# A change to a kernel

A Trainium2 kernel in raw Bass. Each change is traced through the code before it is run; then its result is given, and at the end why.

## The inputs

From the reference program:

~~~python
D_MODEL = 1024
BATCH = 1
SEQ = 512
DEPTH = 2
SSD_D_INNER = D_MODEL
SSD_HEADDIM = 64
SSD_HEADS = SSD_D_INNER // SSD_HEADDIM
SSD_GROUPS = 2
SSD_STATE = 128
SSD_CONV = 5
SSD_CHUNK = 128
MLSTM_D = D_MODEL
MLSTM_HEADS = 8
MLSTM_HEADDIM = MLSTM_D // MLSTM_HEADS
MLSTM_CHUNK = 128
GLA_HEADS = 4
GLA_DK = D_MODEL // 2
GLA_DV = D_MODEL
GLA_HEAD_DK = GLA_DK // GLA_HEADS
GLA_HEAD_DV = GLA_DV // GLA_HEADS
GLA_RANK = 16
GLA_TAU = 16.0
GLA_CHUNK = 64
FFN_DIM = 11 * D_MODEL // 4
FFN_CONV = 3
NORM_EPS = 1e-6
SSD_XBC = SSD_D_INNER + 2 * SSD_GROUPS * SSD_STATE
L0_SPLITS = (SSD_D_INNER, SSD_XBC, 2 * SSD_HEADS, MLSTM_D, MLSTM_D, MLSTM_D, MLSTM_D, 4 * MLSTM_HEADS)
L0_IN = sum(L0_SPLITS)
L0_MIX = SSD_D_INNER + MLSTM_D
L1_SPLITS = (GLA_DK, GLA_DK, GLA_DV, GLA_DV, 2 * GLA_RANK)
L1_IN = sum(L1_SPLITS)
N_EVEN_LAYERS = (DEPTH + 1) // 2
N_ODD_LAYERS = DEPTH // 2
DEPTH_2 = 1
N_HEADS_A = 8
N_KV_HEADS_A = 2
HEAD_DIM_A = 64
IDX_HEADS = 8
IDX_DIM = 64
def setup_inputs(seed=0):
    out = dict(first_inputs(seed))
    for name, value in second_inputs(seed + 1).items():
        if name != "x":
            out[name + "_2"] = value
    return out
def setup_inputs(seed=0):
    import zlib
    import numpy as np
    out = dict(_drawn_inputs(seed))
    spreads = {}
    factors = {'ab_ig_bias': 4.478,
     'g_mix_2': 3.355,
     'b_gate_2': 8.0,
     'g_qa_2': 7.997,
     'g_ka_2': 8.0,
     'g_idx_k_2': 6.44,
     'conv_b_2': 21.535,
     'ln_g_2': 13.498,
     'ln_b_2': 35.763,
     'g_mem_2': 8.0,
     'g_qm_2': 8.0,
     'g_km_2': 8.0,
     'b_rg_2': 64.0,
     'b_re_2': 54.226,
     'g_ffn_2': 5.93}
    for name, (base, spread) in spreads.items():
        noise = np.random.default_rng([zlib.crc32(name.encode()), seed]).standard_normal(out[name].shape)
        drawn = base * np.exp(spread * noise) if base else spread * noise
        out[name] = jnp.asarray(drawn.astype(out[name].dtype))
    for name, factor in factors.items():
        out[name] = (out[name] * factor).astype(out[name].dtype)
    return out
~~~

## The kernel

This version passes the check below. Parts that the changes do not touch are left out, as marked.

~~~python
from contextlib import ExitStack
import numpy as np
import concourse.bass as bass
from concourse import mybir
F32 = mybir.dt.float32
F32R = mybir.dt.float32r
U32 = mybir.dt.uint32
I32 = mybir.dt.int32
ALU = mybir.AluOpType
ACT = mybir.ActivationFunctionType
AX = mybir.AxisListType
P = 128
T = 512
NT = T // P
D = 1024
KD = D // P
BANK = 512
# ... lines 18 to 24 left out
ML_H, ML_D = 8, 128
# ... lines 26 to 44 left out
NE, EPG, NG, EF = 32, 8, 4, 256
# ... lines 46 to 57 left out
        self.sem, self.base = sem, 0
# ... lines 59 to 74 left out
    def sb(name, shape, dt=F32, to=ctx):
        seen[name] = seen.get(name, 0) + 1
        name = name if seen[name] == 1 else f"{name}_{seen[name]}"
        return to.enter_context(nc.sbuf_tensor(name, shape, dt))
# ... lines 79 to 81 left out
    k.ps = ctx.enter_context(nc.psum_tensor("ps", [P, NBANKS, BANK], F32))
# ... lines 83 to 85 left out
    k.ident = sb("ident", [P, P])
# ... lines 87 to 100 left out
    k.sgated, k.ssquared, k.ssummed = signal("head_gated"), signal("head_squared"), signal("head_summed")
# ... lines 102 to 106 left out
    k.turned_read = signal("turned_read")
    k.norm_ready = signal("norm_ready")
    k.x_ready = signal("x_ready")
    k.w_hi_ready, k.w_lo_ready, k.h_hi_ready, k.h_lo_ready, k.products = (
        signal(name) for name in ("w_hi_ready", "w_lo_ready", "h_hi_ready", "h_lo_ready", "products"))
# ... lines 112 to 114 left out
    k.va = signal("step_va")
# ... lines 116 to 120 left out
    k.sb = signal("step_sb")
# ... lines 122 to 164 left out
    k.b, at, bplan = {}, 0, []
# ... lines 166 to 176 left out
    k.later = bplan + [(rows[r:r + ap.shape[0], g, :], ap) for g, r, ap in plan if g > 0]
# ... lines 178 to 301 left out
def project(k, jobs, src=None, tiles=NT, after=(), cold=False, vector=None, scalar=None, load=None, split=True, depth=PIECES, held=None, fresh=True, fill=0):
# ... lines 303 to 310 left out
    for j, (w, layout, _) in enumerate(jobs):
        first, cols = len(accs), w.shape[1]
        count = tiles if layout == "tm" else -(-cols // P)
# ... lines 314 to 357 left out
        block = own.enter_context(nc.Block(no_gpsimd_drain=True))
# ... lines 359 to 464 left out
def project_out(k, lhs, tiles, w, gain, next_gain, after=(), scratch=None, x_back=None, router=None):
# ... lines 466 to 491 left out
    with ExitStack() as own:
# ... lines 493 to 495 left out
        block = own.enter_context(nc.Block(no_gpsimd_drain=True))
# ... lines 497 to 519 left out
        def _(pe):
            def tile(n, t):
                for half in range(2):
                    last = product(nc, k.ps[:, 2 * t + half, :], [h[:, n % ROWS_HELD, t * P:(t + 1) * P] for h in (l_hi, l_lo)],
                                   [h[:, n % ROWS_HELD, half * BANK:(half + 1) * BANK] for h in (w_hi, w_lo)], n == 0, n == tiles - 1,
                                   skip_group_check=True)
# ... lines 526 to 540 left out
            def logits(t):
                pe.wait_ge(*k.turned_read(t + 1))
                for c in range(KD):
                    if c == NT:
                        pe.wait_ge(*router.turned_late(t + 1))
                    last = nc.tensor.matmul(router.logits(t), k.h[:, c, t * P:(t + 1) * P], router.weights[:, c, :], start=(c == 0), stop=(c == KD - 1),
                                            skip_group_check=True)
# ... lines 548 to 767 left out
class Stream:
    def __init__(self, k, jobs, banks, h_hi, h_lo, w_hi, w_lo, depth):
# ... lines 770 to 772 left out
        self.after, self.done = [], []
# ... lines 774 to 784 left out
        count = 0
# ... lines 786 to 842 left out
def front(k, g, keep, b, xn):
# ... lines 844 to 905 left out
    with nc.Block(no_gpsimd_drain=True) as block:
# ... lines 907 to 934 left out
        def _(pe):
# ... lines 936 to 966 left out
            def scores():
                pe.wait_ge(*conv_ready(XT))
                pe.wait_ge(*x_read(4))
                for grp in range(2):
                    for c in range(NT):
                        last = nc.tensor.matmul(k.ps[:, 6 + grp, chunk(c)], b.bc[:, grp, chunk(c)], b.bc[:, 2 + grp, chunk(c)], start=True, stop=True,
                                                skip_group_check=True)
# ... lines 974 to 993 left out
            def mixed(n):
                c, grp, d, hg = unit(n)
                pe.wait_ge(*w_ready(n + 1))
                pe.wait_ge(*xdt_ready(n // 2 + 1))
                if n == 0:
                    pe.wait_ge(*st_upd(6))
                elif n % 4 == 0:
                    pe.wait_ge(*y_free(n // 4))
                for j in range(4):
                    at = slice((hg * 4 + j) * SSD_P, (hg * 4 + j + 1) * SSD_P)
                    last = nc.tensor.matmul(k.ps[:, 6, at], b.wt[:, n % 2, chunk(j)], b.xdt[:, 2 * grp + d, at], start=(n % 4 == 0 and j == 0), stop=(n % 4 == 3),
                                            skip_group_check=True)
                last.then_inc(y_done.sem, 1)
            def carried(q, which):
# ... lines 1008 to 1010 left out
                before = sum(len(ways(m // 2)) for m in range(q)) + which
# ... lines 1012 to 1070 left out
        def _(act):
# ... lines 1072 to 1077 left out
            def evacuate(a):
                j, n = a // 4, a % 4
                act.wait_ge(*k.products(1 + st.done[a]))
                func, scale = ACT.Copy, 1.0
                if spilled(a):
# ... lines 1083 to 1087 left out
                    if j < 5:
                        scale = ML_D ** -0.5
# ... lines 1090 to 1164 left out
        def _(dve):
# ... lines 1166 to 1287 left out
            def carried(q, which):
# ... lines 1289 to 1291 left out
                before = sum(len(ways(m // 2)) for m in range(q)) + which
# ... lines 1293 to 1789 left out
    for at, layout in ((K0, "cm"), (V0, "tm"), (Z0, "tm"), (Q0, "cm"), (O0, "tm")):
# ... lines 1791 to 1793 left out
    nc, A, sb = k.nc, k.A, k.alloc
# ... lines 1795 to 1895 left out
    for half in range(2):
# ... lines 1897 to 1904 left out
def ffn(k, layer, gain, next_gain, after):
# ... lines 1906 to 1920 left out
        at = 2 * i + (s + half * FT)
# ... lines 1922 to 1927 left out
        sem, base = signal(0)
        engine.wait_ge(sem, i * per + (base + more))
    def up_part(which, s, half):
        at = (4 * s + 2 * which + half) * KD * P
# ... lines 1932 to 1935 left out
        at = [0, 4 * D, 7 * D, 10 * D, 13 * D][n % ROWS_HELD]
# ... lines 1937 to 1949 left out
    with ExitStack() as own:
# ... lines 1951 to 1955 left out
        block = own.enter_context(nc.Block(no_gpsimd_drain=True))
# ... lines 1957 to 2032 left out
        def _(act):
# ... lines 2034 to 2037 left out
            def finish(i, s, ahead, down=()):
                wait(act, k.products, i, 2, s + 1)
                for half in range(2):
                    last = nc.scalar.activation(ybuf[:, s, half, :], bank(s, half), ACT.Identity, bias=column(bias, i, s, half),
                                                scale=column(tap1, i, s, half))
# ... lines 2043 to 2176 left out
def gla_stream(k, jobs, b):
# ... lines 2178 to 2211 left out
    with nc.Block(no_gpsimd_drain=True) as block:
# ... lines 2213 to 2248 left out
        def _(pe):
# ... lines 2250 to 2278 left out
            def scores(h):
# ... lines 2280 to 2284 left out
                for d in range(2):
                    for t in range(NT):
                        last = nc.tensor.matmul(k.ps[:, 4 + d, tok(t)], b.kd[:, tile(d, h), tok(t)], b.q_in[:, tile(d, h), tok(t)], start=True, stop=True,
                                                skip_group_check=True)
# ... lines 2289 to 2552 left out
    nc, A, sb = k.nc, k.A, k.alloc
# ... lines 2554 to 2595 left out
    A.at, M.at = 0, NT * A.heads
# ... lines 2597 to 2599 left out
        at = kind.at + t * kind.heads + h
# ... lines 2601 to 2740 left out
    half = HD // 2
    for t in range(0, NT, 2):
        turns = []
        for h0, n, at in ((0, QK_HEADS, QA0), (QK_HEADS, NIDX + 1, QI0)):
# ... lines 2745 to 2765 left out
    for x, heads, _, at in groups:
# ... lines 2767 to 2773 left out
    for x, heads, gain, at in groups:
        nc.vector.reciprocal(per_head_stat(k, 2, at, heads), per_head_stat(k, 1, at, heads))
    dve.drain()
    for x, heads, gain, at in groups:
# ... lines 2778 to 2780 left out
    for x, heads, gain, at in groups:
# ... lines 2782 to 2888 left out
    for step in range(TOPK // 8):
# ... lines 2890 to 2966 left out
def merge(k, branches, weights, gates, tmp, after, held):
    nc = k.nc
    NB = len(branches)
# ... lines 2970 to 2982 left out
    with ExitStack() as own:
# ... lines 2984 to 2989 left out
        block = own.enter_context(nc.Block(no_gpsimd_drain=True))
# ... lines 2991 to 3047 left out
        def _(act):
            for p, (b, c) in enumerate(pieces):
# ... lines 3050 to 3054 left out
                nc.scalar.copy(w_hi[:, p % PIECES, :], raw(p)).then_inc(k.w_hi_ready.sem, 1)
# ... lines 3056 to 3072 left out
def mixers2(k, next_gain, after, router):
    nc, A, sb = k.nc, k.A, k.alloc
# ... lines 3075 to 3078 left out
        at = GATE_BIAS + b * KD + half * NT
        return lambda j, acc: (dst[:, half * NT + j, :], 1.0, ACT.Sigmoid, k.pcol[:, 5, at + j:at + j + 1])
    with ExitStack() as c:
# ... lines 3082 to 3091 left out
        va = k.pcol[:, 1:1 + NT, :]
# ... lines 3093 to 3100 left out
        with ExitStack() as e:
# ... lines 3102 to 3146 left out
            def roots(n, at, to, width):
                def run(act):
                    act.wait_ge(*k.mean_ready(n))
                    nc.scalar.activation(k.stat[:, 1, at:to], k.stat[:, 0, at:to], ACT.Sqrt, bias=k.eps[:, 0:1], scale=1.0 / width).then_inc(k.root_ready.sem, 1)
# ... lines 3151 to 3179 left out
        causal.heads, causal.width, causal.scale, causal.out = NQ, HD, HD ** -0.5, o_tm
# ... lines 3181 to 3185 left out
        memory.heads, memory.width, memory.scale, memory.out = MH, MD, MD ** -0.5, score
# ... lines 3187 to 3194 left out
        products = u[:, :, :].rearrange("p a b -> p (a b)")[:, 0:2 * D].rearrange("p (n d) -> p n d", n=2)
        merge(k, [oa, gate, om], brw, gates, products, wo, held)
    project_out(k, lambda n: gates[0][:, n, :], KD, A["w_o_2"][0], None, next_gain, after=after, scratch=k.ytmp, router=router)
SLOTS = 2 * T
ROWS = 96
MOST = -(-T // ROWS)
NB = 2 * -(-(NE + SLOTS // ROWS) // 2)
MORE = NB - NE
# ... lines 3203 to 3207 left out
STATIC, STATIC_ROWS = 4, 8
# ... lines 3209 to 3213 left out
def of_choice(s):
    return slice(s * NT, (s + 1) * NT)
def along(ap, shape):
    return spread(ap.rearrange("p (a o) -> p a o", o=1), shape)
def across(ap, shape):
    return spread(ap.rearrange("p (o b) -> p o b", o=1), shape)
def number(k, r, pool):
    def count(out, pattern, base, each=0):
        return k.nc.gpsimd.iota(out, pattern, base=base, channel_multiplier=each, allow_small_or_imprecise_dtypes=True)
    count(r.desc[:, :], [[-1, NE]], NE).then_inc(r.falling.sem, 1)
    count(r.token_id[:, :], [[0, 2], [P, NT]], -NO_TOKEN, 1)
    count(r.slot[:, :], [[1, RUNS], [RUNS, RUN]], 1)
    count(r.limits[:, :], [[ROWS, MOST - 1]], ROWS)
    count(r.beyond[:, :], [[1, MORE]], 0)
# ... lines 3228 to 3233 stand in the diff
    nc = k.nc
    n = NG + NE
    def first(out, values, top, w):
        for t in range(NT):
# ... lines 3238 to 3248 left out
    nc.vector.tensor_reduce(r.top_g[:, :, :], r.gl[:, :, :], AX.X, ALU.max).then_inc(r.group_found.sem, 1)
# ... lines 3250 to 3259 left out
    first(r.one[:, of_choice(0), :], r.el, r.top1, NE).then_inc(r.chosen.sem, 1)
# ... lines 3261 to 3265 left out
    first(r.one[:, of_choice(1), :], r.el, r.top2, NE).then_inc(r.chosen.sem, 1)
def slots(k, r, dve):
# ... lines 3268 to 3275 left out
    for s in range(2):
        nc.vector.tensor_tensor(r.is_slot[:, of_choice(s), :], across(r.slot, [P, NT, ROWS]), along(r.rank[:, of_choice(s)], [P, NT, ROWS]),
                                ALU.is_equal).then_inc(r.slotted.sem, 1)
    dve.wait_ge(*r.tokens_found(1))
    nc.vector.tensor_scalar(r.token[0:ROWS, 0:NE], k.ps[0:ROWS, 6, 0:NE], float(NO_TOKEN), None, ALU.add).then_inc(r.tokens_read.sem, 1)
def layout(k, r, dve):
# ... lines 3282 to 3290 left out
    nc.vector.tensor_tensor(r.pairs[:, :], r.evens[:, :], spread(r.end[:, NE - 1:NE], [P, MORE // 2]), ALU.is_lt)
    nc.vector.scalar_tensor_tensor(out=r.start[:, :], in0=r.end[:, :], scalar=float(NE - 1), in1=r.blocks[:, :], op0=ALU.add, op1=ALU.subtract)
    dve.drain()
    nc.vector.tensor_reduce(r.more[:, :, :], r.ended[:, :, :], AX.X, ALU.add)
# ... lines 3295 to 3301 stand in the diff
    nc = k.nc
    dve.wait_ge(*r.gathered_ends(1))
    shape = [P, 2 * NT, MOST - 1]
    nc.vector.tensor_tensor(r.over_one[:, :, :], along(r.rank, shape), across(r.limits, shape), ALU.is_gt)
# ... lines 3306 to 3319 left out
def slots_beyond(k, r, dve):
    nc = k.nc
    shape = [P, 2 * NT, ROWS]
    nc.vector.tensor_tensor(r.is_slot[:, :, :], across(r.slot, shape), along(r.rank, shape), ALU.is_equal)
    shape = [P, 2 * NT, MORE]
# ... lines 3325 to 3327 left out
    nc.vector.tensor_tensor(r.result_of_block[:, :, :], r.is_block[:, :, :], along(r.result_id, shape), ALU.mult).then_inc(r.slotted.sem, 1)
def shares_of_blocks(k, r, dve):
# ... lines 3330 to 3337 left out
    dve.drain()
    nc.vector.reciprocal(r.share1[:, :, :], r.below[:, :, :])
    dve.drain()
# ... lines 3341 to 3358 stand in the diff
    return n * times + more
def experts(k, r, rows_dram, rows_stored, y_dram, up, dn, picked, out, e):
    nc, A = k.nc, k.A
    wu = up_rows(A["w_up_2"][0])
    wd = A["w_down_2"][0].rearrange("e (t p) n -> e p t n", p=P)
    XB, UB, YB, HB = 0, 2, 4, 6
    MIXED = (2, 6, 0, 4)
# ... lines 3366 to 3368 left out
    def early(n, before):
        return not isinstance(n, tuple) and n < before
    def pair(n, per):
        return n[0] * per + (n[1] // 2 + 1) * per if isinstance(n, tuple) else (n // 2 + 1) * per
    def pairs_before(n):
        return n[0] * 16 + 16 * (n[1] // 2) if isinstance(n, tuple) else 16 * (n // 2)
    def pair_before_last(queue):
        return queue.value_load(r.before_last[0:1, 0:1], min_val=NE // 2 - 2, max_val=NB // 2 - 2)
    def each_block(engine, before, step, after=None, static=STATIC):
        for n in range(static):
            step(n)
            if after is not None:
                after(n)
        with engine.Fori(static // 2, NB // 2 - 1) as i:
            with engine.If(i <= before):
                step((i, 0, NB))
                step((i, 1, NB))
        step((before, 2, 4))
        step((before, 3, 4))
    def later(n, d):
        return (n[0], n[1] + d, n[2]) if isinstance(n, tuple) else n + d
    def last_but_one(n):
        return isinstance(n, tuple) and n[1:] == (2, 4)
# ... lines 3392 to 3396 left out
        half = first // NT
# ... lines 3398 to 3400 left out
    with nc.Block(no_gpsimd_drain=True) as block:
        @block.sync
        def _(sp):
# ... lines 3404 to 3411 left out
            def step(n):
                more = inside(n, 2)
                if more:
                    expert = expert_of(later(n, 2))
                    sp.wait_ge(e.up_split, at_block(n, SPLITS, SPLITS))
                    load_up(later(n, 2), expert, SPLIT_ROWS, e.up_loaded)
                if more:
                    sp.wait_ge(e.whole_done, at_block(n, 1, 1))
                    load_up(later(n, 2), expert, WHOLE_ROWS, e.whole_loaded)
                    sp.wait_ge(e.down_split, at_block(n, 1, 1))
                    load_down(later(n, 2), expert)
# ... lines 3423 to 3425 left out
            before = pair_before_last(nc.sync)
            each_block(sp, before, step)
            for t in range(NT):
                if t % 2 == 0:
                    sp.wait_ge(*r.ring_free(t // 2 + 1))
# ... lines 3431 to 3433 left out
            for t in range(NT):
                sp.wait_ge(*r.combined(t + 1))
# ... lines 3436 to 3438 left out
        def _(pool):
# ... lines 3440 to 3442 left out
            def step(n):
                s = side(n)
                if not early(n, 2):
                    pool.wait_ge(e.turned, at_block(n, 1, -1))
                if not isinstance(n, tuple):
                    gather(n, r.token[0:ROWS, n:n + 1])
                    return
                nc.gpsimd.tensor_copy(e.slot_token[0:ROWS, s:s + 1], r.token[0:ROWS, bass.ds(at_block(n), 1)])
                pool.drain()
                gather(n, e.slot_token[0:ROWS, s:s + 1])
            def scatter(n, index):
                nc.gpsimd.indirect_dma_start(y_dram, bass.IndirectOffsetOnAxis(ap=index, axis=0), e.y[0:ROWS, side(n), :], None, bounds_check=2 * T - 1, oob_is_err=False)\
                    .then_inc(e.y_stored[side(n)], 16)
            def hand_out(n):
                s = side(n)
                pool.wait_ge(e.y_ready, at_block(n, 1, 1))
                if not isinstance(n, tuple):
                    scatter(n, r.result[0:ROWS, n:n + 1])
                    return
# ... lines 3462 to 3480 stand in the diff
            def after(n):
                if n == 3:
                    pool.wait_ge(*r.placed(1))
                    nc.gpsimd.tensor_tensor(r.start[:, :], r.start[:, :], r.own[:, :], ALU.subtract)
                    for s in range(2):
                        nc.gpsimd.tensor_tensor(r.in_own[:, of_choice(s), :], r.one[:, of_choice(s), :], across(r.own, [P, NT, NE]), ALU.mult)
                    pool.drain()
                    for s in range(2):
                        last = nc.gpsimd.tensor_tensor(r.in_ahead[:, of_choice(s), :], r.one[:, of_choice(s), :], across(r.start, [P, NT, NE]), ALU.mult)
                    last.then_inc(r.gathered_ends.sem, 1)
                if n == STATIC_ROWS - 1:
                    pool.wait_ge(*r.tokens_read(2))
            number(k, r, pool)
            pool.wait_ge(*r.group_found(1))
            nc.gpsimd.tensor_tensor(r.ex[:, :, :], r.gl[:, :, :], spread(r.top_g[:, :, :], [P, NT, NG]), ALU.subtract).then_inc(r.below_top.sem, 1)
            for s in range(2):
                pool.wait_ge(*r.chosen(s + 1))
                nc.gpsimd.tensor_tensor(r.token_of[:, of_choice(s), :], r.one[:, of_choice(s), :], along(r.token_id[:, 0:NT], [P, NT, NE]), ALU.mult).then_inc(r.marked.sem, 1)
            nc.gpsimd.tensor_tensor(r.share2[:, :, :], r.top2[:, :, :], r.top1[:, :, :], ALU.subtract).then_inc(r.below_top.sem, 1)
            nc.gpsimd.tensor_tensor(r.result_of[:, :, :], r.one[:, of_choice(1), :], along(r.result_id[:, of_choice(1)], [P, NT, NE]), ALU.mult).then_inc(r.marked.sem, 1)
            pool.wait_ge(*rows_stored(16 * NT))
            pool.wait_ge(*r.tokens_read(1))
# ... lines 3503 to 3510 stand in the diff
        def _(pe):
            def turn_rows(n):
                s = side(n)
                pe.wait_ge(e.gathered[s], pair(n, 16))
                if not early(n, 1):
                    pe.wait_ge(e.x_ready, at_block(n))
# ... lines 3517 to 3519 left out
            def first(n):
                s = side(n)
                out = k.ps[0:ROWS, UB + s, :]
                pe.wait_ge(e.x_ready, at_block(n, 1, 1))
                pe.wait_ge(e.whole_loaded[s], pair(n, 16))
                if not early(n, 2):
                    pe.wait_ge(e.hidden, at_block(n, 1, -1))
# ... lines 3527 to 3529 left out
                for q in range(SPLITS):
                    pe.wait_ge(e.up_split, at_block(n, SPLITS, q + 1))
# ... lines 3532 to 3534 left out
            def turn_hidden(n):
                s = side(n)
                pe.wait_ge(e.hidden, at_block(n, 1, 1))
                if not early(n, 1):
                    pe.wait_ge(e.hid_split, at_block(n))
                for j in range(FTE):
                    last = nc.tensor.transpose(turned_hidden()[:, j * ROWS:(j + 1) * ROWS], e.hid[0:ROWS, s, j * P:(j + 1) * P], k.ident[0:ROWS, 0:ROWS])
                last.then_inc(e.hid_turned, 1)
            def second(n):
                s = side(n)
                pe.wait_ge(e.down_split, at_block(n, 1, 1))
                pe.wait_ge(e.hid_split, at_block(n, 1, 1))
                if not early(n, 1):
                    pe.wait_ge(e.y_ready, at_block(n))
                for half in range(2):
                    for j in range(FTE):
                        last = product(nc, k.ps[0:ROWS, YB + half, :], [h[:, s, j * ROWS:(j + 1) * ROWS] for h in (e.hid_hi, e.hid_lo)],
                                       [w[:, s, j, half * BANK:(half + 1) * BANK] for w in (e.dn_hi, e.dn_lo)], j == 0, j == FTE - 1)
                last.then_inc(e.down_done, 1)
# ... lines 3554 to 3566 stand in the diff
                nc.tensor.matmul(upto, r.tri[:, :], one.rearrange("p t e -> p (t e)"), start=(s == 0), stop=False, skip_group_check=True)
                for b in range(NT - 1):
                    last = nc.tensor.matmul(upto[:, (b + 1) * NE:].rearrange("p (t e) -> p t e", e=NE), r.ones[:, :], spread(one[:, b:b + 1, :], [P, NT - 1 - b, NE]),
# ... lines 3570 to 3588 left out
            def results(out, early, late):
                for t in range(2 * NT):
                    last = nc.tensor.matmul(out, r.is_slot[:, t, :], early[:, t, :] if t < NT else late[:, t - NT, :], start=(t == 0), stop=(t == 2 * NT - 1), skip_group_check=True)
                last.then_inc(r.results_found.sem, 1)
            def after(n):
# ... lines 3594 to 3610 stand in the diff
            ranks(0)
            counts(0)
            fill_wait(k, NBANKS - 1, 1)
            ranks(1)
# ... lines 3615 to 3622 left out
            first(0)
            turn_rows(1)
            pe.wait_ge(*r.placed(1))
            before = pair_before_last(nc.tensor)
# ... lines 3627 to 3640 stand in the diff
                s = side(n)
                if q == 0:
                    act.wait_ge(e.up_loaded[s], pair(n, 16))
                if not early(n, 1):
                    act.wait_ge(e.up_done, at_block(n, SPLITS, q + 1 - SPLITS))
                nc.scalar.copy(e.up_hi[:, 2 * q:2 * q + 2, :], up[s][:, 2 * q:2 * q + 2, :]).then_inc(e.up_cast, 1)
            def split_x(n):
                s = side(n)
                act.wait_ge(e.turned, at_block(n, 1, 1))
                if not early(n, 2):
                    act.wait_ge(e.up_done, at_block(n, SPLITS, -SPLITS))
# ... lines 3652 to 3654 left out
            def silu(n):
                s = side(n)
                act.wait_ge(e.up_done, at_block(n, SPLITS, SPLITS))
                if not early(n, 2):
                    act.wait_ge(e.hidden, at_block(n, 1, -1))
                nc.scalar.activation(e.silu[0:ROWS, s, :], k.ps[0:ROWS, UB + s, 0:EF], ACT.Silu).then_inc(e.silu_ready, 1)
            def split_hidden(n):
                s = side(n)
                act.wait_ge(e.hid_turned, at_block(n, 1, 1))
                if not early(n, 2):
                    act.wait_ge(e.down_done, at_block(n, 1, -1))
                nc.scalar.copy(e.hid_hi[:, s, :], turned_hidden()).then_inc(e.hid_cast, 1)
            def split_down(n):
                s = side(n)
                act.wait_ge(e.down_loaded[s], pair(n, 16))
                if not early(n, 2):
                    act.wait_ge(e.down_done, at_block(n, 1, -1))
                for j in range(FTE):
                    nc.scalar.copy(e.dn_hi[:, s, j, :], dn[s][:, j, :]).then_inc(e.down_cast, 1)
            def result(n):
                s = side(n)
                act.wait_ge(e.down_done, at_block(n, 1, 1))
                if not early(n, 2):
                    act.wait_ge(e.y_stored[s], pairs_before(n))
# ... lines 3679 to 3684 stand in the diff
                if inside(n, 2):
                    split_up(later(n, 2), 0)
# ... lines 3687 to 3701 stand in the diff
                    act.wait_ge(*r.results_found(2))
                    nc.scalar.activation(r.token[0:ROWS, NE:NB], k.ps[0:ROWS, NBANKS - 1, 0:MORE], ACT.Copy, bias=float(NO_TOKEN))
                    nc.scalar.activation(r.result[0:ROWS, NE:NB], k.ps[0:ROWS, NBANKS - 1, MORE:2 * MORE], ACT.Copy, bias=float(NO_TOKEN)).then_inc(r.tokens_read.sem, 1)
            nc.scalar.copy(r.tri[:, :], k.tri[0][:, :]).then_inc(r.rounded.sem, 1)
# ... lines 3706 to 3712 left out
            nc.scalar.copy(r.count[:, :], k.ps[:, 2, 0:NE]).then_inc(r.counted.sem, 1)
# ... lines 3714 to 3717 left out
            before = pair_before_last(nc.scalar)
# ... lines 3719 to 3726 left out
        def _(dve):
            def split_up(n, q):
                s = side(n)
                dve.wait_ge(e.up_cast, at_block(n, SPLITS, q + 1))
                rest(nc.vector, e.up_lo[:, 2 * q:2 * q + 2, :], up[s][:, 2 * q:2 * q + 2, :], e.up_hi[:, 2 * q:2 * q + 2, :]).then_inc(e.up_split, 1)
            def columns(n):
                s = side(n)
                dve.wait_ge(e.turned, at_block(n, 1, 1))
                if not early(n, 2):
                    dve.wait_ge(e.up_done, at_block(n, SPLITS, -SPLITS))
                dve.wait_ge(e.x_cast, at_block(n, 1, 1))
# ... lines 3738 to 3741 left out
            def gated(n):
                s = side(n)
                dve.wait_ge(e.silu_ready, at_block(n, 1, 1))
                if not early(n, 2):
                    dve.wait_ge(e.hid_turned, at_block(n, 1, -1))
                nc.vector.tensor_tensor(e.hid[0:ROWS, s, :], e.silu[0:ROWS, s, :], k.ps[0:ROWS, UB + s, EF:2 * EF], ALU.mult).then_inc(e.hidden, 1)
            def split_hidden(n):
                s = side(n)
                dve.wait_ge(e.hid_cast, at_block(n, 1, 1))
                rest(nc.vector, e.hid_lo[:, s, :], turned_hidden(), e.hid_hi[:, s, :]).then_inc(e.hid_split, 1)
            def split_down(n):
                s = side(n)
                for j in range(FTE):
                    dve.wait_ge(e.down_cast, at_block(n, FTE, j + 1))
                    last = rest(nc.vector, e.dn_lo[:, s, j, :], dn[s][:, j, :], e.dn_hi[:, s, j, :])
                last.then_inc(e.down_split, 1)
            def step(n):
                if inside(n, 1):
                    split_down(later(n, 1))
                if inside(n, 2):
# ... lines 3762 to 3770 stand in the diff
                if inside(n, 1):
                    split_hidden(later(n, 1))
            def after(n):
                if n == 1:
                    blocks_of_choices(k, r, dve)
                if n == 2:
# ... lines 3777 to 3784 stand in the diff
                    dve.drain()
            def add_mixed(t):
                dve.wait_ge(*r.mixed(t + 1))
                nc.vector.tensor_tensor(k.x[:, t, :], k.x[:, t, :], k.ps[:, MIXED[t]:MIXED[t] + 2, :].rearrange("p a b -> p (a b)"), ALU.add).then_inc(r.combined.sem, 1)
# ... lines 3789 to 3794 left out
            dve.wait_ge(*r.results_found(1))
            nc.vector.tensor_scalar(r.result[0:ROWS, 0:NE], k.ps[0:ROWS, 5, 0:NE], float(NO_TOKEN), None, ALU.add).then_inc(r.results_read.sem, 1)
# ... lines 3797 to 3799 left out
            gated(0)
            columns(1)
            split_up(1, 2)
            dve.wait_ge(*r.placed(1))
# ... lines 3804 to 3813 stand in the diff
    return k.gpost[:, 0:KD * (NG + NE)].rearrange("p (t n) -> p t n", t=KD)
def open_moe(k):
    e = Kernel()
    e.weights, e.weights_loaded = router_place(k), k.weights_loaded
# ... lines 3818 to 3838 left out
def moe(k, e, out):
    nc, sb = k.nc, k.alloc
    with ExitStack() as c:
        r = Kernel()
        r.bias_at, r.logits_ready = k.router_bias_at, e.logits_ready
        r.gl, r.el, r.ex, r.others, r.fall, r.top_g, r.top1, r.top2, r.highest, r.below = (
            sb("moe_" + name, [P, NT, w], to=c) for name, w in (("group_logits", NG), ("logits", NE), ("ex", NG), ("others", NG), ("fall", NE), ("top_g", 1), ("top1", 1),
                                                                ("top2", 1), ("highest", 1), ("below", 1)))
        r.one, r.token_of, r.is_slot, r.token_of_block = (
# ... lines 3848 to 3856 stand in the diff
        r.pick, r.in_own, r.in_ahead, r.is_block = (
            sb("moe_" + name, [P, 2 * NT, w], to=c) for name, w in (("pick", NE), ("in_own", NE), ("in_ahead", NE), ("is_block", MORE)))
        r.over_one = sb("moe_over_one", [P, 2 * NT, MOST - 1], to=c)
# ... lines 3860 to 3862 left out
        r.desc, r.own, r.slot, r.limits, r.beyond, r.evens, r.count, r.blocks, r.end, r.start, r.pairs, r.more_pairs, r.bar = (
            sb("moe_" + name, [P, w], to=c) for name, w in (("falling", NE), ("own", NE), ("slot", ROWS), ("limits", MOST - 1), ("beyond", MORE), ("evens", MORE // 2),
                                                            ("count", NE), ("blocks", NE), ("block_end", NE), ("block_start", NE), ("pairs", MORE // 2),
                                                            ("more_pairs", 1), ("bar", 1)))
# ... lines 3867 to 3879 stand in the diff
        e.x_whole = sb("expert_x_whole", [P, 2, WHOLE, ROWS], to=c)
        e.up_hi, e.up_lo = (sb("expert_up_" + name, [P, KD - WHOLE, BANK], F32R, c) for name in ("hi", "lo"))
        flat_h = k.h[:, :, :].rearrange("p c t -> p (c t)")
        e.silu, e.hid = (flat_h[:, n * 2 * EF:(n + 1) * 2 * EF].rearrange("p (s f) -> p s f", s=2) for n in range(2))
        e.dn_hi, e.dn_lo = (sb("expert_down_" + name, [P, 2, FTE, D], F32R, c) for name in ("hi", "lo"))
        e.hid_hi, e.hid_lo = (sb("expert_hid_" + name, [P, 2, FTE * ROWS], F32R, c) for name in ("hi", "lo"))
        e.slot_token, e.slot_result = (sb("expert_slot_" + name, [P, 2], I32, to=c) for name in ("token", "result"))
        e.down_loaded, e.gathered, e.y_stored = ([k.new_count(f"{name}{s}").sem for s in range(2)] for name in ("expert_down_loaded", "rows_gathered", "y_stored"))
# ... lines 3888 to 3890 left out
        e.down_cast, e.down_split, e.hid_cast, e.hid_split, e.down_done, e.y_ready = (
            k.new_count(name).sem for name in ("down_cast", "down_split", "hidden_cast", "hidden_split", "down_done", "y_ready"))
# ... lines 3893 to 3910 left out
    half = HD // 2
# ... lines 3912 to 3928 left out
~~~

## The check

Each version is built for the chip and then run in the instruction-level simulator with its race detector on. The run must end, and the outputs must be finite and agree with the reference within bounds. A version can fail by a data race, a semaphore race, a deadlock, NaN or inf, wrong values, a read of memory that it has not written, or a refusal by the build. The simulator fills memory that was never written with NaN and refuses most reads of bytes that still belong to an earlier tile.

## Change 1, to the kernel above

~~~diff
--- before.py
+++ after.py
@@ -3228,6 +3228,7 @@
     count(r.evens[:, :], [[2, MORE // 2]], 0)
     count(r.own[:, :], [[1, NE]], 0)
     count(r.result_id[:, :], [[T, 2], [P, NT]], -NO_TOKEN, 1)
+    count(r.ids[:, :], [[1, T]], 0)
     count(r.expert[:, 0:NE], [[1, NE]], 0).then_inc(r.numbered.sem, 1)
     pool.drain()
 def choices(k, r, dve):
@@ -3295,7 +3296,8 @@
     nc.vector.tensor_reduce(r.more_pairs[:, :], r.pairs[:, :], AX.X, ALU.add)
     dve.drain()
     nc.vector.tensor_scalar(r.expert[:, NE:NB], r.more[:, :, 0], float(NE - 1), None, ALU.min)
-    nc.vector.tensor_scalar(r.before_last[:, :], r.more_pairs[:, :], float(NE // 2 - 2), None, ALU.add)
+    for n in range(2):
+        nc.vector.tensor_scalar(r.before_last[:, n:n + 1], r.more_pairs[:, :], float(NE // 2 - 2 - 2 * n), None, ALU.add)
     dve.drain()
     nc.vector.sem_inc(r.placed.sem, 1)
 def blocks_of_choices(k, r, dve):
@@ -3341,18 +3343,12 @@
     nc.vector.tensor_tensor(r.share2[:, :, :], r.share2[:, :, :], r.share1[:, :, :], ALU.mult)
     dve.drain()
     shares = r.shares[:, :, 0]
-    for out, block, relation in ((r.share_of_last[:, 0, :], 0, ALU.is_equal), (r.share_of_last[:, 1, :], 1, ALU.is_equal), (r.share_before[:, :], 0, ALU.is_lt)):
+    for out, block, relation in ((r.share_of_last[:, :, 0], 0, ALU.is_equal), (r.share_of_last[:, :, 1], 1, ALU.is_equal), (r.share_before[:, :], 0, ALU.is_lt)):
         nc.vector.scalar_tensor_tensor(out=out, in0=r.block[:, :], scalar=r.last[:, block:block + 1], in1=shares, op0=relation, op1=ALU.mult)
     dve.drain()
-def slots_of_last(k, r, dve):
-    nc = k.nc
-    shape = [P, NT, ROWS]
-    for b in range(2):
-        for s in range(2):
-            nc.vector.tensor_tensor(r.share_of_slot[:, s, b, :, :], r.is_slot[:, of_choice(s), :], along(r.share_of_last[:, b, of_choice(s)], shape), ALU.mult)
+    nc.vector.tensor_copy(r.share_parts[:, :, 0:2], r.share_of_last[:, :, :])
     dve.drain()
-    nc.vector.tensor_tensor(r.share_of_slot[:, 0, :, :, :].rearrange("p b t m -> p (b t m)"), r.share_of_slot[:, 0, :, :, :].rearrange("p b t m -> p (b t m)"),
-                            r.share_of_slot[:, 1, :, :, :].rearrange("p b t m -> p (b t m)"), ALU.add).then_inc(r.mix_built.sem, 1)
+    nc.vector.tensor_tensor(r.share_parts[:, :, 2:4], r.share_of_last[:, :, :], r.share_parts[:, :, 0:2], ALU.subtract).then_inc(r.shares_split.sem, 1)
 def at_block(n, times=1, more=0):
     if isinstance(n, tuple):
         return n[0] * (2 * times) + (n[1] * times + more)
@@ -3462,19 +3458,10 @@
                 nc.gpsimd.tensor_copy(e.slot_result[0:ROWS, s:s + 1], r.result[0:ROWS, bass.ds(at_block(n), 1)])
                 pool.drain()
                 scatter(n, e.slot_result[0:ROWS, s:s + 1])
-            def gather_and_hand_out(n):
-                step(n)
-                if isinstance(n, tuple):
-                    hand_out(later(n, -2))
-                    return
-                hand_out(n - 4)
-                if n == STATIC_ROWS - 1:
-                    hand_out(n - 3)
-                    hand_out(n - 2)
             def free_ring():
                 for s in range(2):
-                    pool.wait_ge(e.y_stored[s], pairs_before((before, 2, 4)))
-                for n in ((before, 2, 4), (before, 3, 4)):
+                    pool.wait_ge(e.y_stored[s], pairs_before((before, 6, 8)))
+                for n in ((before, 6, 8), (before, 7, 8)):
                     pool.wait_ge(e.up_split, at_block(n, SPLITS, SPLITS))
                     pool.wait_ge(e.whole_done, at_block(n, 1, 1))
                     nc.gpsimd.sem_inc(r.ring_free.sem, 1)
@@ -3503,8 +3490,21 @@
             for n in range(4):
                 step(n)
             after(3)
-            before = pair_before_last(nc.gpsimd)
-            each_block(pool, before, lambda n: gather_and_hand_out(n) if isinstance(n, tuple) or n >= 4 else None, lambda n: after(n) if n > 3 else None, STATIC_ROWS)
+            for n in range(4, STATIC_ROWS):
+                step(n)
+                hand_out(n - 4)
+                after(n)
+            before = nc.gpsimd.value_load(r.before_last[0:1, 1:2], min_val=NE // 2 - 4, max_val=NB // 2 - 4)
+            with pool.Fori(STATIC_ROWS // 2 - 2, NB // 2 - 3) as i:
+                with pool.If(i <= before):
+                    for b in range(2):
+                        step((i, 4 + b, 0))
+                        hand_out((i, b, 0))
+            for b in range(2):
+                step((before, 6 + b, 8))
+                hand_out((before, 2 + b, 8))
+            for b in range(2):
+                hand_out((before, 4 + b, 8))
             free_ring()
             pool.drain()
         @block.tensor
@@ -3554,13 +3554,13 @@
             def step(n):
                 if inside(n, 1):
                     first(later(n, 1))
+                if last_but_one(n):
+                    shares_of_slots()
                 if inside(n, 2):
                     turn_rows(later(n, 2))
                 second(n)
                 if inside(n, 1):
                     turn_hidden(later(n, 1))
-                if last_but_one(n):
-                    turn_shares()
             def ranks(s):
                 upto, one = k.ps[:, 1, 0:NT * NE], r.one[:, of_choice(s), :]
                 pe.wait_ge(*r.chosen(s + 1))
@@ -3594,17 +3594,17 @@
                 if n == 3:
                     tokens(NBANKS - 1, MORE, in_blocks_beyond, r.token_of_block)
                     results(k.ps[0:ROWS, NBANKS - 1, MORE:2 * MORE], r.result_of_block, r.result_of_block[:, NT:2 * NT, :])
-            def turn_shares():
-                pe.wait_ge(*r.mix_built(1))
-                for b in range(2):
-                    for t in range(NT):
-                        last = nc.tensor.transpose(k.ps[0:ROWS, XB + b, t * P:(t + 1) * P], r.share_of_slot[:, 0, b, t, :], k.ident[:, :])
-                last.then_inc(r.mix_turned.sem, 1)
-            def mixed(t, b):
-                for half in range(2):
-                    last = nc.tensor.matmul(k.ps[:, MIXED[t] + half, :], r.slot_shares[0:ROWS, b, t * P:(t + 1) * P], e.y[0:ROWS, b, half * BANK:(half + 1) * BANK],
-                                            start=(b == 0), stop=(b == 1), skip_group_check=True)
-                if b == 1:
+            def shares_of_slots():
+                pe.wait_ge(*r.shares_split(1))
+                for t in range(2 * NT):
+                    last = nc.tensor.matmul(k.ps[0:ROWS, XB, 0:4], r.is_slot[:, t, :], r.share_parts[:, t, :], start=(t == 0), stop=(t == 2 * NT - 1))
+                last.then_inc(r.shares_moved.sem, 1)
+            def mixed(t, b, half):
+                out, at = k.ps[:, MIXED[t] + half, :], slice(half * BANK, (half + 1) * BANK)
+                for n, y in enumerate((e.dn_hi, e.dn_lo)):
+                    last = nc.tensor.matmul(out, r.at_slot[0:ROWS, b, t * P:(t + 1) * P], y[0:ROWS, 0, b, at], start=(b == 0 and n == 0), stop=(b == 1 and n == 1),
+                                            skip_group_check=True)
+                if b == 1 and half == 1:
                     last.then_inc(r.mixed.sem, 1)
             fill_wait(k, NBANKS - 1, 4)
             pe.wait_ge(*r.rounded(2))
@@ -3627,14 +3627,17 @@
             turn_hidden(0)
             pe.wait_ge(*r.results_read(1))
             each_block(pe, before, step, after)
-            pe.wait_ge(*r.mix_copied(1))
+            pe.wait_ge(*r.results_split(2))
             for t in range(NT - 1):
-                mixed(t, 0)
-            pe.wait_ge(e.y_ready, at_block((before, 3, 4), 1, 1))
-            for t in range(NT - 1):
-                mixed(t, 1)
-            for b in range(2):
-                mixed(NT - 1, b)
+                for half in range(2):
+                    mixed(t, 0, half)
+            for half in range(2):
+                pe.wait_ge(*r.results_split(3 + half))
+                mixed(0, 1, half)
+            for t in range(1, NT):
+                for b in ((1,) if t < NT - 1 else (0, 1)):
+                    for half in range(2):
+                        mixed(t, b, half)
         @block.scalar
         def _(act):
             def split_up(n, q):
@@ -3679,6 +3682,12 @@
                 for half in range(2):
                     last = nc.scalar.copy(e.y[0:ROWS, s, half * BANK:(half + 1) * BANK], k.ps[0:ROWS, YB + half, :])
                 last.then_inc(e.y_ready, 1)
+            def last_result(b, n):
+                act.wait_ge(*r.shares_read(1))
+                act.wait_ge(e.down_done, at_block(n, 1, 1))
+                for half in range(2):
+                    at = slice(half * BANK, (half + 1) * BANK)
+                    nc.scalar.activation(e.dn_hi[0:ROWS, 0, b, at], k.ps[0:ROWS, YB + half, :], ACT.Copy, scale=r.share_of_slot[0:ROWS, b:b + 1]).then_inc(r.results_cast.sem, 1)
             def step(n):
                 if inside(n, 1):
                     split_down(later(n, 1))
@@ -3687,15 +3696,19 @@
                     split_up(later(n, 2), 1)
                 if inside(n, 1):
                     silu(later(n, 1))
+                if last_but_one(n):
+                    split_hidden(later(n, 1))
+                    last_result(0, n)
+                    last_result(1, later(n, 1))
+                    return
+                if isinstance(n, tuple) and n[1:] == (3, 4):
+                    return
                 if inside(n, 2):
                     split_x(later(n, 2))
                     split_up(later(n, 2), 2)
                 result(n)
                 if inside(n, 1):
                     split_hidden(later(n, 1))
-                if last_but_one(n):
-                    act.wait_ge(*r.mix_turned(1))
-                    nc.scalar.copy(r.slot_shares[0:ROWS, :, :], k.ps[0:ROWS, XB:XB + 2, :]).then_inc(r.mix_copied.sem, 1)
             def after(n):
                 if n == 3:
                     act.wait_ge(*r.tokens_found(2))
@@ -3762,9 +3775,14 @@
                     split_up(later(n, 2), 0)
                     split_up(later(n, 2), 1)
                 if last_but_one(n):
-                    slots_of_last(k, r, dve)
+                    slots_of_last(n)
                 if inside(n, 1):
                     gated(later(n, 1))
+                if last_but_one(n):
+                    shares_of_slots()
+                    split_hidden(later(n, 1))
+                    split_result(0)
+                    return
                 if inside(n, 2):
                     columns(later(n, 2))
                     split_up(later(n, 2), 2)
@@ -3777,8 +3795,25 @@
                     slots_beyond(k, r, dve)
                 if n == 3:
                     shares_of_blocks(k, r, dve)
-            def add_picked(t):
-                for s in range(2):
+            def slots_of_last(n):
+                dve.wait_ge(*r.tokens_read(2))
+                nc.vector.tensor_copy(r.last_token[0:ROWS, :], r.token[0:ROWS, bass.ds(at_block(n), 2)])
+                dve.drain()
+                for b in range(2):
+                    nc.vector.tensor_scalar(r.at_slot[0:ROWS, b, :], r.ids[0:ROWS, :], r.last_token[0:ROWS, b:b + 1], None, ALU.is_equal)
+            def shares_of_slots():
+                dve.wait_ge(*r.shares_moved(1))
+                nc.vector.tensor_reduce(r.share_of_slot[0:ROWS, :].rearrange("p (b o) -> p b o", o=1), k.ps[0:ROWS, XB, 0:4].rearrange("p (h b) -> p b h", b=2),
+                                        AX.X, ALU.add).then_inc(r.shares_read.sem, 1)
+                dve.drain()
+            def split_result(b):
+                for half in range(2):
+                    at = slice(half * BANK, (half + 1) * BANK)
+                    dve.wait_ge(*r.results_cast(2 * b + half + 1))
+                    nc.vector.scalar_tensor_tensor(out=e.dn_lo[0:ROWS, 0, b, at], in0=k.ps[0:ROWS, YB + half, :], scalar=r.share_of_slot[0:ROWS, b:b + 1],
+                                                   in1=e.dn_hi[0:ROWS, 0, b, at], op0=ALU.mult, op1=ALU.subtract).then_inc(r.results_split.sem, 1)
+            def add_picked(t, choices):
+                for s in choices:
                     dve.wait_ge(r.row_picked[2 * t + s], 16)
                     nc.vector.scalar_tensor_tensor(out=k.x[:, t, :], in0=picked[:, 2 * t + s, :], scalar=r.share_before[:, s * NT + t:s * NT + t + 1], in1=k.x[:, t, :],
                                                    op0=ALU.mult, op1=ALU.add)
@@ -3804,10 +3839,13 @@
             before = pair_before_last(nc.vector)
             split_hidden(0)
             each_block(dve, before, step, after)
-            for t in range(NT - 1):
-                add_picked(t)
+            add_picked(0, (0, 1))
+            add_picked(1, (0,))
+            split_result(1)
+            add_picked(1, (1,))
+            add_picked(2, (0, 1))
             add_mixed(0)
-            add_picked(NT - 1)
+            add_picked(3, (0, 1))
             for t in range(1, NT):
                 add_mixed(t)
 def router_place(k):
@@ -3848,9 +3886,11 @@
             sb("moe_" + name, [P, 2 * NT, w], F32R, c) for name, w in (("one", NE), ("token_of", NE), ("is_slot", ROWS), ("token_of_block", MORE)))
         r.shares = sb("moe_shares", [P, 2 * NT, 1], to=c)
         r.share1, r.share2 = (r.shares[:, of_choice(s), :] for s in range(2))
-        r.share_of_last = sb("moe_share_of_last", [P, 2, 2 * NT], to=c)
-        r.share_of_slot = sb("moe_share_of_slot", [P, 2, 2, NT, ROWS], to=c)
-        r.slot_shares = sb("moe_slot_shares", [P, 2, T], to=c)
+        r.share_of_last = sb("moe_share_of_last", [P, 2 * NT, 2], to=c)
+        r.share_parts = sb("moe_share_parts", [P, 2 * NT, 4], F32R, c)
+        r.share_of_slot, r.last_token = (sb("moe_" + name, [P, 2], to=c) for name in ("share_of_slot", "last_token"))
+        r.ids = sb("moe_ids", [P, T], to=c)
+        r.at_slot = sb("moe_at_slot", [P, 2, T], F32R, c)
         r.result_of, r.result_of_block = (sb("moe_" + name, [P, n, w], F32R, c) for name, n, w in (("result_of", NT, NE), ("result_of_block", 2 * NT, MORE)))
         r.last = sb("moe_last", [P, 2], to=c)
         r.tri, r.ones = (sb("moe_" + name, [P, P], F32R, c) for name in ("tri", "ones"))
@@ -3867,13 +3907,13 @@
         r.token_id, r.result_id, r.rank, r.full, r.block, r.ahead, r.share_before = (
             sb("moe_" + name, [P, 2 * NT], to=c) for name in ("token_id", "result_id", "rank", "full", "block", "ahead", "share_before"))
         r.expert = sb("moe_expert", [P, NB], I32, to=c)
-        r.before_last = sb("moe_before_last", [P, 1], I32, to=c)
+        r.before_last = sb("moe_before_last", [P, 2], I32, to=c)
         r.token, r.result = (sb("moe_" + name, [P, NB], I32, to=c) for name in ("token", "result"))
         r.falling, r.numbered, r.group_found, r.below_top, r.chosen, r.marked = k.ga, k.da, k.mean_ready, k.root_ready, k.vb, k.norm_ready
         r.rounded, r.ranked, r.counts_found, r.counted, r.slotted = k.sa, k.pa, k.pb, k.sb, k.vc
         r.tokens_found, r.tokens_read, r.placed, r.exps, r.gathered_ends = k.pc, k.acc_free, k.vd, k.acc_ready, k.x_ready
-        r.results_found, r.results_read, r.mix_built, r.mix_turned, r.mix_copied, r.mixed, r.combined, r.ring_free = (
-            k.products, k.h_hi_ready, k.h_lo_ready, k.w_hi_ready, k.w_lo_ready, k.turned_read, k.va, k.sgated)
+        r.results_found, r.results_read, r.shares_split, r.shares_moved, r.shares_read, r.results_cast, r.results_split, r.mixed, r.combined, r.ring_free = (
+            k.products, k.h_hi_ready, k.h_lo_ready, k.w_hi_ready, k.w_lo_ready, k.ssquared, k.ssummed, k.turned_read, k.va, k.sgated)
         r.row_picked = [k.new_count(f"row_picked{n}").sem for n in range(2 * NT)]
         e.rows, e.y = (k.ytmp[:, 2 * n:2 * n + 2, :] for n in range(2))
         e.x_hi, e.x_lo = (sb("expert_x_" + name, [P, 2, KD - WHOLE, ROWS], F32R, c) for name in ("hi", "lo"))
~~~

### Trace

1. Hunks in order, what each touches.
 - `number`: an iota fills new `r.ids` with 0..511.
 - `layout`: `r.before_last` becomes two columns, offsets 14 and 12.
 - `shares_of_blocks`: `share_of_last` becomes [P, 8, 2]. `slots_of_last` on whole slot masks goes; `share_parts` (hi, lo) and `shares_split` come.
 - Pool: `gather_and_hand_out` goes; `free_ring` uses indices 6 and 7 of 8; a separate loop reads column 1 of `before_last`.
 - PE `step`, `shares_of_slots`, `mixed`: `turn_shares` goes; bank `XB` columns 0:4; `mixed` reads `at_slot`, `e.dn_hi`, `e.dn_lo`.
 - PE tail: waits on `results_split` replace those on `mix_copied` and `y_ready`.
 - ACT: `last_result`, and early returns for the last two blocks.
 - DVE: new `slots_of_last`, `shares_of_slots`, `split_result`; `add_picked` takes choices.
 - Allocation and signal names, `k.ssquared` and `k.ssummed` among them.

2. Constants: ROWS = 96, SLOTS = 1024, NE = 32, so NB = 2*ceil(42/2) = 42, MORE = 10. Column 0 of `before_last` (call it B) runs 14..19, and column 1 is B-2, 12..17. The loads give bounds 12 and 17, which agree. Both columns are written before the `dve.drain()` that precedes `r.placed`, and Pool's `after(3)` waits `r.placed(1)`.

3. Pool loop by hand. Static n = 4..7 gathers 4..7 and hands out 0..3. `Fori(2, 18)`: i = 2 gathers 8, 9 and hands out 4, 5; i = 10 gathers 24, 25 and hands out 20, 21; i = B-2 gathers 2B, 2B+1 and hands out 2B-4, 2B-3. The tail gathers 2B+2, 2B+3, hands out 2B-2, 2B-1, and then 2B, 2B+1. No block is missed, and the last two are never scattered, as in the old code.

4. Does the handout lag of four starve anyone? `result(n)` waits for the scatter of n-2. `step(n)` on Pool waits `e.turned` n-1, which block n-2's turn in PE step n-4 supplies. PE reaching that needs results up to n-6 (`y_ready` in `second(n-5)`), hence scatters up to n-8, already issued. The steady state advances.

5. `free_ring`: `pairs_before((before, 6, 8))` = 16(B-2)+48 = 16(B+1), and each side has B+1 scatters (blocks 0..2B+1). The counts match.

6. Index buffers: may `e.slot_result` be overwritten while scatter n-2 reads it? `hand_out(n)` waits `y_ready` n+1, whose `result(n)` waited for `e.y_stored` of n-2. That closes it.

7. `r.ids` is written before `pool.drain()` in `number`; Pool's later increments (`below_top`, `gathered_ends`) come after that drain, and DVE waits `gathered_ends(1)` before its end steps. `slots_of_last` reads `r.token` columns 2B+2 and 2B+3, at most 41 of 42, after `tokens_read(2)`. In bounds and written.

8. Share arithmetic: `out[m, 0:4]` sums `is_slot` times (hi0, hi1, lo0, lo1); the reduce views it as `p (h b) -> p b h` and adds hi to lo. That gives the share of slot m in block b. Operands of the matmul are all F32R, and DVE reads a single PSUM tensor. Sound.

9. Is bank `XB` free for `shares_of_slots` on PE? It follows `first(later(n, 1))`, which waits `x_ready` for block 2B+3, the last block turned into that area. `turn_rows` reuses the area on the same semaphore. Its exact increment is in left-out lines.

10. The removed `result(n)` in the last two blocks carried an increment: `last.then_inc(e.y_ready, 1)`. Who waits on it? Pool's `hand_out` waits at most for block 2B+1, i.e. `y_ready` >= 2B+2. The PE tail wait `at_block((before, 3, 4), 1, 1)` was removed. A third waiter is `second`, in unchanged lines:
 `if not early(n, 1): pe.wait_ge(e.y_ready, at_block(n))`.

11. Values for it. On ACT, `result` runs for blocks 0..2B+1, one increment each, so `y_ready` ends at 2B+2. For n = (before, 2, 4), `last_but_one` holds: ACT does `split_hidden`, `last_result(0, n)`, `last_result(1, ...)` and returns. For (before, 3, 4) it returns too. `last_result` increments only `r.results_cast`.

12. PE at n = (before, 2, 4): `second` waits `y_ready` >= 2B+2, which is met by block 2B+1's result. It then writes YB and raises `down_done` to 2B+3. PE at n = (before, 3, 4): `second` waits `y_ready` >= 2B+3. With B = 14 that is 31, against a final value of 30.

13. Could another printed line supply the increment? DVE's `split_result` increments `r.results_split`; `mixed`, Pool and SP do not increment `y_ready`. `e.y_ready` is a fresh `new_count`, not shared in the printed names. An additional unseen increment would have disturbed the one-per-block count that `hand_out` and `second` rely on in the base code, where `result` already ran for every block. The diff's line offsets show `second` unchanged: it lies between the hunks at 3503 and 3554, and the offsets there agree.

14. Consequences: `down_done` never reaches 2B+4, so `last_result(1, later(n, 1))` on ACT blocks at `act.wait_ge(e.down_done, at_block(n, 1, 1))`. DVE's `split_result(1)` then lacks `results_cast(3)`, and PE itself stands in `second`, before the tail. Everything stops. Nor is that wait superfluous: block 2B+3's products go to the YB banks that `last_result(0)` and `split_result(0)` read.

15. Remaining places, briefly. `dn_hi[.., 0, 0]` is overwritten after `down_done` of the even last block, which alone read side 0. `mixed` into banks 2, 3, 6, 7, 0, 1 starts after `results_split(2)`, which follows `gated`, the share read and `split_hidden` on DVE. Banks 4, 5 wait for `results_split(4)`. These orders are sound, though they are never reached in full.

16. Weighing: nothing met earlier stands out, neither an illegal operand nor an unwritten read. The missing `y_ready` increment for block 2B+2 occurs on every schedule and for every B from 14 to 19. The forecast is that the run hangs, with PE waiting in the last block's `second`, ACT on `down_done` and DVE on `results_cast`.

Verdict before the run: it deadlocks (chance of passing: 4 in 100).

### Result

The version deadlocked.

~~~text
DeadlockException: Deadlock detected!
simulate(): machine quiescent with 45 timeline(s) still parked — deadlock:
  core 0 I-16047: parked on SemWait { wait: SyncWait { sync_type: semaphore, id: 127, ant_name: Some("step_va"), wait_mode: sem_ge_imm, wait_value: Some(141), wait_reg: None }, receive_overhead_ns: 0 }
  core 0 I-16874: parked on SemWait { wait: SyncWait { sync_type: semaphore, id: 245, ant_name: Some("y_ready"), wait_mode: sem_ge_reg, wait_value: None, wait_reg: Some("PE_tmp_16850") }, receive_overhead_ns: 29 }
~~~

## Trying a fix

Steps 10 to 14 found this fault: the parked `y_ready` wait, with its count in `PE_tmp_16850`, fits `second` for the last block, and `step_va` 141 likely follows from it. The repair must supply the release of the `YB` banks: `results_split(2)` marks both their readers done.

~~~diff
--- before.py
+++ after.py
@@ -3546,5 +3546,8 @@
                 pe.wait_ge(e.hid_split, at_block(n, 1, 1))
                 if not early(n, 1):
-                    pe.wait_ge(e.y_ready, at_block(n))
+                    if isinstance(n, tuple) and n[1:] == (3, 4):
+                        pe.wait_ge(*r.results_split(2))
+                    else:
+                        pe.wait_ge(e.y_ready, at_block(n))
                 for half in range(2):
                     for j in range(FTE):
~~~

`split_result(0)` needs only block 2B+2's `down_done`, the moved shares and the turned hidden rows, all supplied before PE reaches the last `second`, so no cycle forms. Each DVE increment follows ACT's cast of the same half, so both reads of `YB` precede the new writes. `y_ready` keeps its counts for earlier blocks. The risk left is a race or wrong value in the tail, which the hang hid; the run is likelier to pass than not. Chance of passing: 77 in 100.

The patched version passed the check.

The run confirms that `results_split(2)` ends the hang and, with the new tail now reached, that values and orders pass the check; the patched version was not run on a chip. It cures the fault without surplus order, since both waited increments mark reads of the `YB` banks that this product overwrites, and gives up no part of the change. The tail's own `results_split(2)` wait on PE is now redundant.

## Why change 1 failed

The rule comes from the code: `second` asks for one `y_ready` increment per earlier block, so every block but the last must raise `y_ready` once its `YB` banks are read, or the wait must name another release. Before the change, block 2B+2's `last.then_inc(e.y_ready, 1)` gave the count and told PE that the `YB` banks were read.

A chip would hang as well (not run): the Trainium skill's page on debugging hangs lists unsatisfiable semaphore waits as a cause.

The trace in hindsight. Steps 10 to 12 decided it: they listed the waiters on `y_ready`, found `second`, and counted 2B+3 needed against 2B+2 supplied. Step 14's account of ACT and DVE stopping behind PE follows from the code, though the message prints neither.

Recounted and holding: step 2's offsets 14 and 12, step 3's Pool loop, step 5's 16(B+1).

Step 9 left the increment of `x_ready` to left-out lines. Step 13 inferred that no unseen line raises `y_ready`; the parked wait, whose count is not printed, and the pass of a patch that replaces only the last block's wait settle that doubt together. The orders called sound in step 15 were only partly within the first run's reach; the patched version goes through all of them and passes.

To carry over. When a change skips a per-block routine for the last blocks, list every wait on each semaphore that routine incremented, waits in unchanged functions included, and compare the highest count that each of them asks for with the new final count.
